# A change to a kernel

A Trainium2 kernel in raw Bass. Each change is traced through the code before it is run; then its result is given, and at the end why.

## The inputs

From the reference program:

~~~python
D_MODEL = 1024
BATCH = 1
SEQ = 512
DEPTH = 2
MEM_LEN = 256
EPS = 1e-6
N_EVEN = (DEPTH + 1) // 2
N_ODD = DEPTH // 2
HEAD_DIM = 64
SWA_Q_HEADS = (D_MODEL // 2) // HEAD_DIM
SWA_KV_HEADS = SWA_Q_HEADS // 4
WINDOW = 128
SWA_Q_COLS = SWA_Q_HEADS * HEAD_DIM
SWA_KV_COLS = SWA_KV_HEADS * HEAD_DIM
SWA_COLS = SWA_Q_COLS + 2 * SWA_KV_COLS
RWKV_HEADS = (D_MODEL // 2) // HEAD_DIM
RWKV_WIDTH = RWKV_HEADS * HEAD_DIM
RWKV_DECAY_RANK = 64
RWKV_A_RANK = 64
RWKV_GATE_RANK = 128
RWKV_COLS = 3 * RWKV_WIDTH + RWKV_DECAY_RANK + RWKV_A_RANK + RWKV_GATE_RANK
RWKV_LN_EPS = 64e-5
EVEN_IN_COLS = SWA_COLS + RWKV_COLS
EVEN_MIX_WIDTH = SWA_Q_COLS + RWKV_WIDTH
GLA_HEADS = 4
GLA_KEY_WIDTH = D_MODEL // 2
GLA_VAL_WIDTH = D_MODEL
GLA_DK = GLA_KEY_WIDTH // GLA_HEADS
GLA_DV = GLA_VAL_WIDTH // GLA_HEADS
GLA_GATE_RANK = 16
GLA_GATE_NORM = 16.0
GLA_CHUNK = 64
ODD_IN_COLS = 2 * GLA_KEY_WIDTH + 2 * GLA_VAL_WIDTH + GLA_GATE_RANK
XA_HEADS = 4
XA_HEAD_DIM = 128
~~~

The reference program's inputs, by name, type and shape:

~~~text
x: float32 [1, 512, 1024]
mem: float32 [1, 256, 1024]
norm_mix: float32 [2, 1024]
norm_xattn: float32 [2, 1024]
norm_moe: float32 [2, 1024]
norm_final: float32 [1024]
ev_w_in: float32 [1, 1024, 2560]
ev_sinks: float32 [1, 8]
ev_mu: float32 [1, 1792]
ev_w0: float32 [1, 512]
ev_w2: float32 [1, 64, 512]
ev_a0: float32 [1, 512]
ev_a2: float32 [1, 64, 512]
ev_g2: float32 [1, 128, 512]
ev_k_k: float32 [1, 512]
ev_k_a: float32 [1, 512]
ev_r_k: float32 [1, 8, 64]
ev_lnx_w: float32 [1, 512]
ev_lnx_b: float32 [1, 512]
ev_w_out: float32 [1, 1024, 1024]
od_w_in: float32 [1, 1024, 3088]
od_gate_up: float32 [1, 16, 512]
od_gate_b: float32 [1, 512]
od_onorm: float32 [1, 256]
od_w_out: float32 [1, 1024, 1024]
mem_norm: float32 [1024]
mem_wk: float32 [1024, 512]
mem_wv: float32 [1024, 512]
xa_wq: float32 [2, 1024, 512]
xa_wo: float32 [2, 512, 1024]
moe_w_group: float32 [2, 1024, 4]
moe_b_group: float32 [2, 4]
moe_w_expert: float32 [2, 1024, 32]
moe_b_expert: float32 [2, 32]
moe_w1: float32 [2, 32, 1024, 512]
moe_w3: float32 [2, 32, 1024, 512]
moe_w2: float32 [2, 32, 512, 1024]
~~~

## The kernel

This version passes the check below. Parts that the changes do not touch are left out, as marked.

~~~python
from contextlib import ExitStack
import concourse.bass as bass
from concourse import mybir
from concourse.alu_op_type import AluOpType as ALU
F32 = mybir.dt.float32
I32 = mybir.dt.int32
U32 = mybir.dt.uint32
ACT = mybir.ActivationFunctionType
AX = mybir.AxisListType
P = 128
SEQ, D, MEM = 512, 1024, 256
KD = D // P
TT = SEQ // P
MT = MEM // P
HD = 64
CH = 128
# ... lines 17 to 22 stand in the diff
GATE_NORM = 16.0
NEG = -1e30
# ... lines 25 to 40 left out
LOADS = [("ev_kvx", 0), ("ev_q", 2), ("ev_k", 1), ("ev_r", 2), ("ev_v", 0), ("ev_o0", 1), ("ev_o1", 0),
# ... lines 42 to 53 left out
SCORES_AT, TURN_AT, PV_AT, SUM_AT = (1, 6, 12, 18), (5, 11, 17, 22), (6, 12, 18, 23), (8, 11)
MEM_BANK = (0, 1, 4, 5)
# ... lines 56 to 62 stand in the diff
TURN_BANK = (0, 2, 3, 0)
def use_of(name):
# ... lines 65 to 71 left out
class Steps:
    def __init__(self, eng, sem):
        self.eng, self.sem, self.n, self.base = eng, sem, 0, 0
    def did(self, ins):
        ins.then_inc(self.sem, 1)
        self.n += 1
    def settle(self):
        self.eng.wait_ge(self.sem, self.base + self.n)
    def then(self, ins):
        self.did(ins)
        self.settle()
# ... lines 83 to 88 left out
def halves(ap, l):
    blocks = ap.rearrange("p (b h w) -> p b h w", h=2, w=1 << l)
    return blocks[:, :, 0, :], blocks[:, :, 1, :]
def trunk(nc, a, hrows, out):
    with ExitStack() as ctx:
        KB = 1024
        cursor = [16512]
        def sb(name, shape, dt=F32, at=None):
            size = 4
            for n in shape[1:]:
                size *= n
            if at is None:
                at = cursor[0]
                cursor[0] += -(-size // 32) * 32
            return nc.alloc_sbuf_tensor_at(name, shape, dt, offset=at, align_bytes=4)
        XT = sb("XT", [P, KD, SEQ])
        HT_AT = cursor[0]
        HT = sb("HT", [P, KD, SEQ])
        RING = cursor[0]
# ... lines 108 to 110 left out
        WORK = cursor[0]
        cursor[0] += 72 * KB
        ident = sb("ident", [P, P])
        ones = sb("ones", [P, P])
        pair = sb("pair", [P, P])
        tri = sb("tri", [P, 2, P])
        level = sb("level", [P, LEVELS, P])
# ... lines 118 to 141 left out
        S3 = RING + 48 * KB
        sqT = sb("sqT", [P, 4, SEQ], at=S3)
        skT = sb("skT", [P, 5 * P], at=S3 + 8 * KB)
        sv = sb("sv", [P, 5, P], at=S3 + 8 * KB + 2560)
        smask = sb("smask", [P, 2, 2 * P], at=S3 + 14 * KB)
        sp = sb("sp", [P, 8, 2 * P], at=S3 + 16 * KB)
        spT = sb("spT", [P, 16 * P], at=S3 + 24 * KB)
        AR = sb("AR", [P, 4, 2, CH], at=S3)
        BT = sb("BT", [P, 4, CH], at=S3 + 4 * KB)
        KT = sb("KT", [P, 4, CH], at=S3 + 6 * KB)
        TOK = sb("TOK", [P, 4, 512], at=S3 + 8 * KB)
# ... lines 153 to 160 stand in the diff
        Us = sb("Us", [P, 4, 2, HD], at=HT_AT + 4 * KB)
        CS = sb("CS", [P, 4, CH], at=HT_AT + 6 * KB)
        Dp = sb("Dp", [P, 4, CH], at=WORK + 60 * KB)
        Em = sb("Em", [P, 4, CH], at=WORK + 62 * KB)
        Sn = sb("Sn", [P, 4, 2, HD], at=WORK + 64 * KB)
        Fm = sb("Fm", [P, 4, P], at=HT_AT)
        Sd = sb("Sd", [P, 4, P], at=HT_AT + 2 * KB)
        VC = sb("VC", [P, 4, CH], at=WORK + 68 * KB)
        Ep = sb("Ep", [P, 4, CH], at=WORK + 70 * KB)
        Epp = Dp
        GG = sb("GG", [P, 4, SEQ], at=RING + 40 * KB)
        KN = sb("KN", [P, 4, SEQ], at=S3 + 32 * KB)
        CS0 = sb("CS0", [P, 4, CH], at=S3 + 40 * KB)
        Dp0 = sb("Dp0", [P, 4, CH], at=S3 + 42 * KB)
        Em0 = sb("Em0", [P, 4, CH], at=WORK + 68 * KB)
        kmul = sb("kmul", [P, 2, SEQ], at=S3 + 44 * KB)
        RH = sb("RH", [P, 4, CH], at=WORK + 56 * KB)
        mid = small[:, 0, 0:4]
        pc = small[:, 1, 0:4]
        fc = small[:, 2, 0:4]
        fp = small[:, 8, 0:4]
# ... lines 182 to 250 left out
        nit, nitf = tab("nit", [P, 2], I32), tab("nitf", [P, 2])
        bei, bef = tab("bei", [P, NBLK], I32), tab("bef", [P, NBLK])
        idx = tab("idx", [P, NPAIR], I32)
# ... lines 254 to 266 left out
        ps = ctx.enter_context(nc.psum_tensor("ps", [P, 8, 512], F32))
        s = {n: ctx.enter_context(nc.semaphore(n)) for n in (
            "v_step", "a_step", "g_step",
            "ident_in", "consts", "gain_in", "par_in", "brow_in", "par_turned", "par_ready", "row_root", "row_diag", "x_turned", "lora_in",
            "xt_ready", "sq_ready", "scaled_a", "scaled_v", "og_silu", "sq_added", "sum_ready", "rstd_ready", "h_ready", "proj_done", "proj_taken", "res_done",
# ... lines 272 to 278 stand in the diff
            "hh_half", "wr_in", "mx_in", "mx_sq", "mx_added", "mx_sum", "mx_root", "mx_rs", "logit_done", "lt_in",
            "plan_v", "plan_a", "plan_p", "plan_g", "slot_hot", "rows_made", "slots_in", "h_turned", "h_taken", "h_stored",
# ... lines 281 to 288 left out
        def _(sp):
# ... lines 290 to 306 left out
            for h, name in enumerate(("ev_o0", "ev_o1")):
                w = a["ev_w_out"][0][:, 512 * h:512 * h + 512]
                dst = W8[dict(LOADS)[name]]
                sources[name] = [(dst[0:64, 0:4, :], w[0:256, :].rearrange("(j d) n -> d j n", d=HD)),
                                 (dst[64:128, 0:4, :], w[256:512, :].rearrange("(j d) n -> d j n", d=HD)),
                                 (dst[:, 4:8, :], w[512:1024, :].rearrange("(k p) n -> p k n", p=P))]
            def load(name):
                slot, _, former = use_of(name)
                if former:
                    sp.wait_ge(s[former[0]], former[1])
                for dst, src in sources[name]:
                    if len(dst.shape) == 3 and len(src.shape) == 2:
                        src = src.rearrange("(k p) n -> p k n", p=P)
                    sp.dma_start(dst, src).then_inc(w_loaded[slot], 16)
# ... lines 321 to 376 left out
            dst = out[0].rearrange("(t p) d -> t p d", p=P)
            for t in range(TT):
                sp.wait_ge(s["f_taken"], t + 1)
                sp.dma_start(dst[t], osb[:, t, :]).then_inc(s["out_stored"], 16)
            sp.wait_ge(s["out_stored"], 16 * TT)
        @block.gpsimd
        def _(pool):
# ... lines 384 to 400 left out
            for l in range(LEVELS):
                h = 1 << l
                half = level[:, l, :].rearrange("p (b h w) -> p b h w", h=2, w=h)[:, :, 1, :]
# ... lines 404 to 417 left out
            def even():
                def from_middle(c, t, CS=CS, Dp=Dp):
                    pool.wait_ge(s["ck_scan"], c + 1)
                    pool.sem_inc(s["go"], 1)
                    g.tensor_tensor(CS[:, :, :], CS[:, :, :], mid.unsqueeze(2).broadcast_to([P, 4, CH]), ALU.subtract).then_inc(s["ck_mid"], 1)
                    pool.wait_ge(s["ck_mid"], c + 1)
                    pool.sem_inc(s["go"], 1)
                    g.tensor_tensor(Dp[:, :, :], CS[:, :, :], SGt[:, :, t], ALU.subtract).then_inc(s["ck_cs"], 1)
# ... lines 426 to 429 left out
                def mask_keys(c, i):
                    q, r = SCORES[i]
                    part = MK[:, 2 * q:2 * q + 2, r, :, :].rearrange("p j x t -> p j (x t)")
# ... lines 433 to 442 stand in the diff
                for c in range(NCH):
                    t = slice((c + 1) * CH, (c + 2) * CH)
                    following = c + 1 < NCH
                    pool.wait_ge(s["ck_el"], c + 1)
                    pool.wait_ge(s["ck_y_in"], c + 1)
# ... lines 448 to 471 stand in the diff
                acc = squares[:, 0, :]
# ... lines 473 to 478 left out
            def odd():
                for c in range(NCH):
# ... lines 481 to 483 left out
                    g.tensor_tensor(yh, yh, grs[:, :, :].unsqueeze(2).broadcast_to([P, 4, 2, CH]), ALU.mult).then_inc(s["g_half"], 1)
# ... lines 485 to 531 left out
        def _(act):
# ... lines 533 to 545 left out
            for name, (c0, k) in PARAMS.items():
                if name == "norm_mix":
                    continue
                src = a[name]
                while len(src.shape) > 1:
                    src = src.rearrange({2: "a b -> (a b)", 3: "a b c -> (a b c)"}[len(src.shape)])
                act.dma_start(prow[c0:c0 + k, :], src.rearrange("(r p) -> r p", p=P)).then_inc(s["par_in"], 16)
# ... lines 553 to 560 left out
            def norm(src, squares, width):
                for k in range(KD):
                    sc.activation(squares[:, k, :], src[:, k, :], ACT.Square).then_inc(s["sq_ready"], 1)
                n["norm"] += 1
                factor(width)
            def scaled(dst, squares, weight, first, step=1):
                for k in range(KD):
                    act.wait_ge(s["xt_ready"], n["xt"] - 7 + k)
                    if k % step == 0:
                        sc.activation(dst[:, k, :], XT[:, k, :], ACT.Copy, scale=col(weight, first + k)).then_inc(s["scaled_a"], 1)
# ... lines 571 to 584 left out
            def inverse_root(dst, src, count, eps, sem=None, value=None):
# ... lines 586 to 592 left out
            def take(dst, src=None, last=True, func=ACT.Copy, **k):
                act.wait_ge(s["proj_done"], n["proj"] + 1)
                if src is None:
                    src = ps[:, n["proj"] % 2, :]
# ... lines 597 to 600 left out
            def even():
# ... lines 602 to 607 left out
                def swa_pt(b):
                    act.wait_ge(s["sm_turned"], b + 1)
                    sc.activation(spT[:, :].rearrange("p (b n) -> p b n", b=4), ps[:, 4:8, :], ACT.Copy).then_inc(s["sm_pt"], 1)
                def swa_out(b):
                    act.wait_ge(s["sm_pv"], b + 1)
                    sc.activation(SO[:, :, b * P:b * P + P], ps[:, 2, :].rearrange("p (j q) -> p j q", j=4), ACT.Copy).then_inc(s["sm_out"], 1)
# ... lines 614 to 625 left out
                def gate_tile(j):
                    act.wait_ge(s["gate_done"], j + 1)
                    sc.activation(GG[:, j, :], ps[:, 3, :], ACT.Copy).then_inc(s["gate_in"], 1)
# ... lines 629 to 631 left out
                def decays(c, CS=CS, Dp=Dp, Em=Em):
# ... lines 633 to 636 left out
                    sc.activation(pc, mid, ACT.Exp, scale=-DECAY).then_inc(s["ck_exp"], 1)
# ... lines 638 to 688 left out
                def turned(c, k):
                    act.wait_ge(s["ck_turned"], 4 * c + k + 1)
                    sc.activation(TOK[:, k, :], ps[:, TURN_BANK[k], :], ACT.Copy).then_inc(s["ck_tok"], 1)
                for c in range(NCH):
                    for k in range(4):
                        turned(c, k)
                    for i, (q, r) in enumerate(SCORES):
                        act.wait_ge(s["ck_kmat"], 4 * c + i + 1)
                        sc.activation(MK[:, 2 * q:2 * q + 2, r, :, :].rearrange("p j x t -> p j (x t)"),
# ... lines 698 to 710 stand in the diff
                    sc.activation(Us[:, :, :, :].rearrange("p j r v -> p (j r v)"), ps[:, 0, :], ACT.Copy).then_inc(s["u_in"], 1)
                    act.wait_ge(s["ck_y"], c + 1)
                    sc.activation(HT[:, 4:8, c * CH:c * CH + CH], ps[:, 3, :].rearrange("p (j t) -> p j t", j=4),
                                  ACT.Copy).then_inc(s["ck_y_in"], 1)
# ... lines 715 to 717 left out
                inverse_root(At[:, :, :], ps[:, 4:8, :], HD, 1).then_inc(s["post_a"], 1)
# ... lines 719 to 721 left out
                for q in range(4):
                    st.then(sc.activation(memT[:, 2 * q:2 * q + 2, :], ps[:, MEM_BANK[q], :].rearrange("p (k t) -> p k t", k=2), ACT.Copy))
                norm(memT, memN, MEM)
                n["xt"] += 8
            def cross(L):
# ... lines 727 to 744 left out
                def take_turned(h):
                    act.wait_ge(s["sm_turned"], off + h + 1)
                    sc.activation(xpT[h][:, :, :], ps[:, 2:4, :], ACT.Copy).then_inc(s["sm_pt"], 1)
# ... lines 748 to 760 left out
                for h in range(4):
                    act.wait_ge(s["sm_pv"], 4 + 4 * L + h + 1)
                    sc.activation(xo[:, h, :], ps[:, (n["proj"] + h) % 2, :], ACT.Copy).then_inc(s["sm_out"], 1)
                n["xt"] += 8
            def odd():
# ... lines 766 to 782 left out
                def take_keys(c):
                    act.wait_ge(s["g_turned"], c + 1)
                    sc.activation(gkt[:, :], ps[:, 7, :], ACT.Copy).then_inc(s["g_tok"], 1)
# ... lines 786 to 796 left out
                for c in range(NCH):
# ... lines 798 to 800 left out
                    sc.activation(HT[:, :, c * CH:c * CH + CH], y, ACT.Copy).then_inc(s["g_sq"], 1)
# ... lines 802 to 808 left out
            def moe(L, pairs):
                for k in range(KD):
                    act.wait_ge(s["xt_ready"], n["xt"] - 7 + k)
                    sc.activation(HT[:, k, :], XT[:, k, :], ACT.Copy, scale=col("norm_moe", 8 * L + k)).then_inc(s["mx_in"], 1)
# ... lines 813 to 816 left out
                sc.activation(LT[0:NR, :], ps[0:NR, 4, :], ACT.Copy).then_inc(s["lt_in"], 1)
# ... lines 818 to 837 left out
                def take_hidden(b, i):
                    act.wait_ge(s["hh_done"], i * 2 + (pairs * 2 + (b + L + 3)))
                    sc.activation(hs[b][:, :].rearrange("p (k q) -> p k q", k=4), ps[:, 2 + b, :].rearrange("p (q k) -> p k q", k=4), ACT.Copy).then_inc(s["hs_in"], 1)
# ... lines 841 to 876 left out
        def _(pe):
            te = nc.tensor
            n = {"proj": 0, "norm": 0, "xt": 8, "added": 0}
            def mm(o, l, r, first=True, last=True):
                return te.matmul(o, l, r, start=first, stop=last)
# ... lines 882 to 885 left out
            te.transpose(ps[:, 0, 0:16], prow[0:16, :], ident[0:16, 0:16]).then_inc(s["par_turned"], 1)
# ... lines 887 to 925 left out
            def weights(name):
                slot, loaded, _ = use_of(name)
# ... lines 928 to 942 left out
            def even():
                pe.wait_ge(s["xt_ready"], 1)
                pe.wait_ge(s["row_diag"], 1)
                mm(ps[:, 7, :], ones[:, :], rs[:, :]).then_inc(s["sum_ready"], 1)
# ... lines 947 to 949 left out
                for j in range(2):
                    o = 256 + j * P
                    for k in range(KD):
                        if j == 0:
                            normed(k)
                        if j == 1 and k == 4:
# ... lines 956 to 958 left out
                            mm(ps[:, 2, P:P + 80], ones[0:1, :], brow[0:1, :]).then_inc(s["par_turned"], 1)
# ... lines 960 to 962 left out
                def lora_tile(i):
# ... lines 964 to 969 left out
                    mm(ps[:, LORA_BANK[i], :], lora[q, 0, j * P:j * P + P], X2[q, 0, :]).then_inc(s["lora_done"], 1)
# ... lines 971 to 1020 left out
                def sum_keys(j):
# ... lines 1022 to 1026 left out
                    mm(ps[:, 3 - j % 2, :], pair[:, :], Vt[:, j, :]).then_inc(s["pre_p"], 1)
                def gate_tile(j):
                    if j:
                        pe.wait_ge(s["gate_in"], j)
                    mm(ps[:, 3, :], lora[:, 1, j * P:j * P + P], X2[:, 1, :]).then_inc(s["gate_done"], 1)
                def attend(half):
                    if half in SCORES_AT:
                        scores(SCORES_AT.index(half))
                    if half in PV_AT:
                        pv(PV_AT.index(half))
# ... lines 1037 to 1042 left out
                    if half in TURN_AT:
                        turn(TURN_AT.index(half))
                    if half in GATE_AT:
                        gate_tile(GATE_AT.index(half))
                half = 0
                for name in ("ev_k", "ev_r", "ev_v"):
                    slot = weights(name)
                    for j in range(4):
                        pe.wait_ge(s["proj_taken"], n["proj"] - 1)
                        for k in range(KD):
# ... lines 1053 to 1055 left out
                            ins = mm(bank(), W8[slot][:, k, j * P:j * P + P], HT[:, k, :], k == 0, k == KD - 1)
                        n["proj"] += 1
                        ins.then_inc(s["proj_done"], 1)
                def part(o, l, r, first):
                    return te.matmul(o, l, r, start=first, stop=False, skip_group_check=True)
                def score(lt, q, sem):
                    for j in (2 * q, 2 * q + 1):
                        for r in range(2):
                            rr = slice(64 * r, 64 * r + 64)
                            ins = mm(ps[:, 4 + 2 * q + r, 256 * (j % 2):256 * (j % 2) + 256], lt[rr, j, :],
                                     AR[rr, j, :, :].rearrange("p x t -> p (x t)"))
                            if j == 2 * q + 1:
# ... lines 1068 to 1076 stand in the diff
                    score(KT, 1, "ck_kmat")
                    score(KT, 0, "ck_kmat")
                def turn_chunk(c, k):
                    src = (AR[:, :, 0, :], BT[:, :, :], KT[:, :, :], VC[:, :, :])[k]
                    for j in range(4):
                        ins = te.transpose(ps[:, TURN_BANK[k], j * P:j * P + P], src[:, j, :], ident[:, :])
# ... lines 1083 to 1093 left out
                pe.wait_ge(s["proj_taken"], n["proj"])
                pe.wait_ge(s["sm_out"], 4)
# ... lines 1096 to 1154 stand in the diff
                        for j in range(4):
                            part(ps[:, 1, j * P:j * P + P], TOK[:, 2, j * P:j * P + P], TOK[:, 3, j * P:j * P + P], j == 0)
                    for j in range(4):
                        for r in range(2):
                            h = 64 * (2 * j + r)
                            part(ps[64 * r:64 * r + 64, 3, j * P:j * P + P], TOK[:, 3, h:h + 64], MK[:, j, r, 1, :], False)
                    pe.wait_ge(s["u_in"], c + 1)
                    for j in range(4):
                        for r in range(2):
                            ins = part(ps[64 * r:64 * r + 64, 3, j * P:j * P + P], Us[:, j, r, :], MA[c % 2][:, j, r, 1, :], False)
                    ins.then_inc(s["ck_y"], 1)
                    if c + 1 < NCH:
                        for j in range(4):
                            ins = part(ps[:, 1, j * P:j * P + P], TOK[:, 1, j * P:j * P + P], Us[:, j, :, :].rearrange("p r v -> p (r v)"), False)
# ... lines 1169 to 1171 left out
                def half_tile(mt):
# ... lines 1173 to 1176 left out
                    for k in range(4):
                        ins = mm(ps[:, 2 + mt % 2, :], W8[slots[mt // 4]][:, k, P * (mt % 4):P * (mt % 4) + P], SO[:, k, :], k == 0, k == 3)
                    ins.then_inc(s["half_done"], 1)
                def head_sums(src):
                    for j in range(4):
                        ins = mm(ps[:, 4 + j, :], pair[:, :], src(j))
# ... lines 1183 to 1196 left out
                pe.wait_ge(s["ck_y_in"], NCH + 1)
                pe.wait_ge(s["bonus_in"], 4)
# ... lines 1199 to 1293 left out
            def odd():
# ... lines 1295 to 1354 left out
                pe.wait_ge(s["g_out"], NCH // 2)
                pe.wait_ge(s["g_sq"], 2 * NCH)
# ... lines 1357 to 1362 left out
                pe.wait_ge(s["g_out"], NCH)
                pe.wait_ge(s["g_tok"], NCH - 1)
# ... lines 1365 to 1505 left out
        def _(dve):
            st = Steps(dve, s["v_step"])
            ve = nc.vector
            n = {"norm": 0, "xt": 8}
            def bcast(ap, shape):
                return ap.broadcast_to(shape)
# ... lines 1512 to 1523 left out
            def norm(src, dst, width, gain, first):
                n["norm"] += 1
                dve.wait_ge(s["rstd_ready"], n["norm"] - 1)
                for k in range(KD):
                    ve.scalar_tensor_tensor(dst[:, k, :], src[:, k, :], col(gain, first + k), rs[:, 0:width], ALU.mult, ALU.mult).then_inc(s["h_ready"], 1)
# ... lines 1529 to 1536 left out
            def take(dst, i, parts=P):
                dve.wait_ge(s["proj_done"], i + 1)
                dve.wait_ge(s["proj_taken"], i)
                ve.tensor_tensor(dst, ps[0:parts, i % 2, :], rs[0:parts, :], ALU.mult).then_inc(s["proj_taken"], 1)
            def even():
# ... lines 1542 to 1552 left out
                def begin_softmax(b):
                    dve.wait_ge(s["sm_scored"], b + 1)
                    dve.wait_ge(s["sm_turned"], b)
                    st.then(ve.scalar_tensor_tensor(sp[:, :, :], ps[:, 4:8, :].rearrange("p b (h k) -> p (b h) k", h=2), HD ** -0.5,
                                                    bcast(smask[:, min(b, 1), :].unsqueeze(1), [P, 8, 2 * P]), ALU.mult, ALU.add))
# ... lines 1558 to 1561 left out
                def end_softmax(b):
# ... lines 1563 to 1565 left out
                    ve.tensor_tensor(sp[:, :, :], sp[:, :, :], bcast(srec.unsqueeze(2), [P, 8, 2 * P]), ALU.mult).then_inc(s["sm_norm"], 1)
                tiles = [X2[:, 0, :], X2[:, 1, :]] + [t[:, j, :] for t in (Kt, Rt, Vt) for j in range(4)]
                def shift(i):
# ... lines 1569 to 1579 stand in the diff
                def bound_sum(j):
                    dve.wait_ge(s["pre_p"], j + 1)
# ... lines 1582 to 1586 left out
                cumulate(first, CS0)
# ... lines 1588 to 1621 left out
                dve.wait_ge(s["ck_exp"], 1)
                ve.tensor_tensor(AR[:, :, 1, :], Rt[:, :, first], Ep[:, :, :], ALU.mult)
                ve.tensor_tensor(AR[:, :, 0, :], KKt[:, :, first], Dp0[:, :, :], ALU.mult)
                ve.tensor_tensor(BT[:, :, :], At[:, :, first], Em0[:, :, :], ALU.mult)
# ... lines 1626 to 1656 stand in the diff
                    dve.wait_ge(s["bonus_sum"], j + 1)
                    ve.tensor_tensor(Vt[:, j, :], ps[:, BONUS_BANK[j], :], Vt[:, j, :], ALU.mult).then_inc(s["bonus_in"], 1)
                    dve.wait_ge(s["bonus_in"], j + 1)
                    ve.scalar_tensor_tensor(Vt[:, j, :], Vt[:, j, :], col("ev_lnx_b", j), GG[:, j, :], ALU.add, ALU.mult)
# ... lines 1661 to 1700 stand in the diff
                        st.then(ve.tensor_tensor(Sf, Sf, bcast(fp.unsqueeze(2), [P, 4, P]), ALU.mult))
                        dve.wait_ge(s["ck_sd"], c + 1)
# ... lines 1703 to 1708 left out
                ve.scalar_tensor_tensor(HT[:, 4:8, :], ps[:, 4:8, :], -1.0 / HD, HT[:, 4:8, :], ALU.mult, ALU.add).then_inc(s["post_v"], 1)
# ... lines 1710 to 1727 left out
            def cross(L):
# ... lines 1729 to 1738 left out
                def weigh(h):
# ... lines 1740 to 1742 left out
                    ve.tensor_tensor(xp[:, h % 2, :, :], xp[:, h % 2, :, :], bcast(srec[:, q].unsqueeze(2), [P, 4, MEM]), ALU.mult).then_inc(s["sm_norm"], 1)
# ... lines 1744 to 1756 left out
            def odd():
# ... lines 1758 to 1768 left out
                def mask(c):
                    dve.wait_ge(s["g_mat"], c + 1)
                    ve.tensor_tensor(gat[:, :, :], ps[:, 6, :].rearrange("p (h t) -> p h t", h=4),
                                     bcast(tri[:, 1, :].unsqueeze(1), [P, 4, CH]), ALU.mult).then_inc(s["g_masked"], 1)
# ... lines 1773 to 1785 left out
                ve.tensor_tensor(cs, cs, bcast(mids, [P, 4 * NCH, CH]), ALU.subtract).then_inc(s["g_cs"], 1)
# ... lines 1787 to 1804 left out
                for c in range(NCH):
                    if c:
                        mask(c)
                    if c + 1 < NCH:
                        dve.wait_ge(s["g_added"], c + 1)
                        st.then(ve.tensor_tensor(gsn[:, :, :], ps[:, 4:6, :].rearrange("p b (h v) -> p (b h) v", h=2), gsn[:, :, :], ALU.add))
                        ve.tensor_tensor(gsn[:, :, :], gsn[:, :, :], bcast(gnext[:, :, c:c + 1], [P, 4, 256]), ALU.mult).then_inc(s["g_state"], 1)
# ... lines 1812 to 1816 left out
            def moe(L, pairs):
# ... lines 1818 to 1833 left out
                ve.tensor_tensor(gex[:, :, :], groups, bcast(gm[:, :].unsqueeze(2), [P, TT, NG]), ALU.subtract).then_inc(s["plan_v"], 1)
# ... lines 1835 to 1851 left out
                ve.tensor_tensor(dv[:, :].unsqueeze(2), e8[:, :, 1:2], e8[:, :, 0:1], ALU.subtract).then_inc(s["plan_v"], 1)
# ... lines 1853 to 1858 left out
                ve.tensor_tensor(hot[:, :, :, :].rearrange("p t j c -> p (t j) c"), bcast(io[:, 0:BLK].unsqueeze(1), [P, 8, BLK]),
                                 bcast(nm[:, :, :].rearrange("p t j -> p (t j)").unsqueeze(2), [P, 8, BLK]), ALU.is_equal).then_inc(s["slot_hot"], 1)
# ... lines 1861 to 1971 left out
~~~

## The check

Each version is built for the chip and then run in the instruction-level simulator with its race detector on. The run must end, and the outputs must be finite and agree with the reference within bounds. A version can fail by a data race, a semaphore race, a deadlock, NaN or inf, wrong values, a read of memory that it has not written, or a refusal by the build. The simulator fills memory that was never written with NaN and refuses most reads of bytes that still belong to an earlier tile.

## Change 1, to the kernel above

~~~diff
--- before.py
+++ after.py
@@ -17,6 +17,8 @@
 NCH = SEQ // CH
 LEVELS = 7
 SQUARE = 5
+CORNER = 6
+IX, IV, IU = 4 * LEVELS, 4 * (LEVELS - 1), 2 * (LEVELS - 1)
 EPS = 1e-6
 GN_EPS = 64e-5
 DECAY = 0.6065306597126334
@@ -56,7 +58,8 @@
 SQUARES_ADDED = (1, KD, KD, KD, KD, KD)
 LOGITS_AT = (3, 5, 7)
 X_ORDER = (7, 1, 2, 3, 4, 5, 6, 0)
-BONUS_BANK = (7, 6, 5, 7)
+BONUS_BANK = (7, 3, 7, 3)
+INVERSE_BANK = ((2, 6), (4, 5))
 GATE_AT = (16, 17, 19, 20)
 LORA_BANK = (2, 3, 4, 5, 6, 7, 2, 3)
 SCORES = [(1, 0), (1, 1), (0, 0), (0, 1)]
@@ -153,8 +156,7 @@
         MA = [sb(f"MA{b}", [P, 4, 2, 2, CH], at=(S3 + 16 * KB, RING + 32 * KB)[b]) for b in range(2)]
         MK = sb("MK", [P, 4, 2, 2, CH], at=S3 + 24 * KB)
         XI = [sb(f"XI{r}", [P, 4, CH], at=S3 + (32 + 8 * r) * KB) for r in range(2)]
-        XJ = [sb(f"XJ{r}", [P, 4, CH], at=S3 + (34 + 8 * r) * KB) for r in range(2)]
-        TL = [sb(f"TL{r}", [P, 4, CH], at=S3 + (36 + 8 * r) * KB) for r in range(2)]
+        XJ = [[sb(f"XJ{r}_{b}", [P, 4, CH], at=S3 + (34 + 8 * r + 2 * b) * KB) for r in range(2)] for b in range(2)]
         UL = [sb(f"UL{r}", [P, 4, CH], at=S3 + (38 + 8 * r) * KB) for r in range(2)]
         AKV = sb("AKV", [P, 512], at=HT_AT)
         WT = sb("WT", [P, 4, CH], at=HT_AT + 2 * KB)
@@ -272,7 +274,7 @@
             "sm_scored", "sm_max", "sm_exp", "sm_norm", "sm_turned", "sm_pt", "sm_pv", "sm_out",
             "shifted", "lora_done", "lora_taken", "kk_max", "pre_a", "pre_p", "post_v", "post_a", "post_p", "gate_done", "gate_in", "bonus_sum", "bonus_p", "bonus_in", "half_done", "half_in",
             "ck_scan", "ck_mid", "ck_cs", "ck_rh", "ck_sn", "ck_exp", "ck_el", "ck_vc", "ck_turned", "ck_tok", "ck_mat", "ck_masked", "ck_kmat", "ck_kraw", "ck_kmask", "ck_sd", "ck_y", "ck_y_in", "ck_s",
-            "iv_tl", "iv_tr", "iv_u", "iv_ul", "iv_v", "iv_x", "akv_done", "akv_in", "wt_done", "wt_in", "u_done", "u_in",
+            "iv_id", "iv_j", "iv_u", "iv_ul", "iv_v", "iv_x", "akv_done", "akv_in", "wt_done", "wt_in", "u_done", "u_in",
             "og_in", "g_cs", "g_exp", "g_scaled", "g_turned", "g_tok", "g_mat", "g_masked", "g_y", "g_sq", "g_sum", "g_ln", "g_rs",
             "g_added", "g_state", "g_half", "g_out",
             "mem_in", "mem_turned", "gup_in",
@@ -433,10 +435,6 @@
                     pool.wait_ge(s["ck_kraw"], 4 * c + i + 1)
                     g.tensor_tensor(part, part, tri[:, :, :].rearrange("p x t -> p (x t)").unsqueeze(1).broadcast_to([P, 2, 2 * CH]),
                                     ALU.mult).then_inc(s["ck_kmask"], 1)
-                def mask_level(c, l):
-                    pool.wait_ge(s["iv_u"], c * (2 * LEVELS - 2) + 2 * (l - 1))
-                    g.tensor_tensor(TL[1][:, :, :], MA[c % 2][:, :, 1, 0, :],
-                                    level[:, l, :].unsqueeze(1).broadcast_to([P, 4, CH]), ALU.mult).then_inc(s["iv_tr"], 1)
                 from_middle(0, slice(0, CH), CS0, Dp0)
                 pool.wait_ge(s["shifted"], 14)
                 values(0)
@@ -448,24 +446,19 @@
                     g.tensor_copy(RH[:, :, :], AR[:, :, 1, :]).then_inc(s["ck_rh"], 1)
                     mask_keys(c, 0)
                     mask_keys(c, 1)
-                    mask_level(c, 2)
                     mask_keys(c, 2)
                     mask_keys(c, 3)
-                    mask_level(c, 3)
                     if following:
                         from_middle(c + 1, t)
                         values(c + 1)
-                    mask_level(c, 4)
                     if following:
                         pool.wait_ge(s["ck_kmat"], 4 * c + 4)
                         pool.wait_ge(s["ck_rh"], c + 1)
                         pool.wait_ge(s["ck_exp"], c + 2)
                         g.tensor_tensor(AR[:, :, 1, :], Rt[:, :, t], Ep[:, :, :], ALU.mult)
-                    mask_level(c, 5)
                     if following:
                         g.tensor_tensor(AR[:, :, 0, :], KKt[:, :, t], Epp[:, :, :], ALU.mult)
                         g.tensor_tensor(BT[:, :, :], At[:, :, t], Em[:, :, :], ALU.mult)
-                    mask_level(c, 6)
                     if following:
                         g.tensor_tensor(KT[:, :, :], Kt[:, :, t], Em[:, :, :], ALU.mult).then_inc(s["ck_el"], 1)
             def add_squares(i, squares, width=SEQ):
@@ -698,13 +691,17 @@
                                       ps[:, 4 + 2 * q + r, :].rearrange("p (j n) -> p j n", j=2), ACT.Copy).then_inc(s["ck_kraw"], 1)
                     for l in range(1, LEVELS):
                         for r in range(2):
-                            act.wait_ge(s["iv_u"], c * (2 * LEVELS - 2) + (2 * l + r - 1))
+                            act.wait_ge(s["iv_u"], c * IU + (2 * l + r - 1))
                             sc.activation(UL[r][:, :, :].rearrange("p j t -> p (j t)"), ps[:, r, :], ACT.Copy).then_inc(s["iv_ul"], 1)
-                        if l == 2:
+                        if l == 3:
                             act.wait_ge(s["akv_done"], c + 1)
                             sc.activation(AKV[:, :], ps[:, 3, :], ACT.Copy).then_inc(s["akv_in"], 1)
-                        if l == 3 and c + 1 < NCH:
+                        if l == 4 and c + 1 < NCH:
                             decays(c + 1)
+                        if l == 5 and c + 1 < NCH:
+                            for r in range(2):
+                                sc.activation(XJ[(c + 1) % 2][r][:, :, :], ident[:, :].unsqueeze(1).broadcast_to([P, 4, CH]),
+                                              ACT.Copy).then_inc(s["iv_id"], 1)
                     act.wait_ge(s["wt_done"], c + 1)
                     sc.activation(WT[:, :, :].rearrange("p j t -> p (j t)"), ps[:, 2, :], ACT.Copy).then_inc(s["wt_in"], 1)
                     act.wait_ge(s["u_done"], c + 1)
@@ -1068,9 +1065,11 @@
                                 ins.then_inc(s[sem], 1)
                 def score_beta(c):
                     pe.wait_ge(s["ck_el"], c + 1)
+                    if c:
+                        pe.wait_ge(s["iv_x"], c * IX - 2)
                     score(BT, 1, "ck_mat")
                     if c:
-                        pe.wait_ge(s["iv_x"], c * (2 * LEVELS))
+                        pe.wait_ge(s["iv_x"], c * IX)
                     score(BT, 0, "ck_mat")
                 def score_keys(c):
                     pe.wait_ge(s["ck_masked"], 4 * c + 4)
@@ -1096,59 +1095,66 @@
                 open_chunk(0)
                 for c in range(NCH):
                     pe.wait_ge(s["ck_tok"], c * 4 + 4)
+                    XN, MA_ = XJ[c % 2], MA[c % 2]
                     for l in range(1, LEVELS):
                         for r in range(2):
-                            k = 2 * (l - 1) + r
-                            pe.wait_ge(s["iv_x"], c * (2 * LEVELS) + (k + 1))
-                            pe.wait_ge(s[("iv_tl", "iv_tr")[r]], c * (LEVELS - 1) + l)
                             if c and l == 1 and r == 1:
                                 pe.wait_ge(s["ck_sd"], c)
                             for j in range(4):
-                                ins = mm(ps[:, r, j * P:j * P + P], TL[r][:, j, :], XI[r][:, j, :])
+                                if j % 2 == 0:
+                                    pe.wait_ge(s["iv_x"], c * IX + 4 * (l - 1) + 2 * r + j // 2 + 1)
+                                ins = mm(ps[:, r, j * P:j * P + P], MA_[:, j, r, 0, :], XI[r][:, j, :])
                             ins.then_inc(s["iv_u"], 1)
                         if l == 1:
                             pe.wait_ge(s["ck_kraw"], 4 * c + 4)
                         if c == NCH - 1 and l <= 4:
                             pe.wait_ge(s["bonus_p"], l)
+                            if l == 3:
+                                pe.wait_ge(s["bonus_in"], 1)
                             if l == 4:
-                                pe.wait_ge(s["bonus_in"], 1)
+                                pe.wait_ge(s["akv_in"], c + 1)
                             mm(ps[:, BONUS_BANK[l - 1], :], pair[:, :], KKt[:, l - 1, :]).then_inc(s["bonus_sum"], 1)
-                        if c == NCH - 1 and l == SQUARE:
-                            pe.wait_ge(s["bonus_in"], 3)
-                        if l == 2:
+                        if l == 3:
                             pe.wait_ge(s["ck_kmask"], 4 * c + 4)
+                            if c == NCH - 1:
+                                pe.wait_ge(s["bonus_in"], 2)
                             for j in range(4):
                                 for r in range(2):
                                     h = 64 * (2 * j + r)
                                     ins = mm(ps[:, 3, h:h + 64], MK[:, j, r, 0, :], TOK[:, 3, h:h + 64])
                             ins.then_inc(s["akv_done"], 1)
                         for r in range(2):
-                            k = 2 * (l - 1) + r
-                            pe.wait_ge(s["iv_ul"], c * (2 * LEVELS - 2) + (k + 1))
+                            pe.wait_ge(s["iv_ul"], c * IU + 2 * (l - 1) + r + 1)
+                            if l == CORNER:
+                                pe.wait_ge(s["iv_j"], 4 * c + 2 * r + 2)
                             for j in range(4):
                                 if l == SQUARE:
-                                    mm(ps[:, 5 + r, j * HD:j * HD + HD], XJ[r][:, j, :], halves(UL[r][:, j, :], l)[0])
-                                ins = mm(ps[:, (2, 4)[r], j * HD:j * HD + HD], UL[r][:, j, :], halves(XJ[r][:, j, :], l)[1])
-                            ins.then_inc(s["iv_v"], 1)
+                                    mm(ps[:, 5 + r, j * 32:j * 32 + 32], XN[r][:, j, :], UL[r][:, j, 0:32])
+                                half_bank = INVERSE_BANK[r][0 if l == SQUARE else j // 2]
+                                ins = mm(ps[:, half_bank, j * HD:j * HD + HD], UL[r][:, j, :], halves(XN[r][:, j, :], l)[1])
+                                if j % 2:
+                                    ins.then_inc(s["iv_v"], 1)
                     if c + 1 < NCH:
                         score_beta(c + 1)
-                    pe.wait_ge(s["iv_x"], (c + 1) * (2 * LEVELS))
+                    pe.wait_ge(s["iv_x"], (c + 1) * IX)
                     for j in range(4):
                         for r in range(2):
                             h = 64 * (2 * j + r)
-                            ins = mm(ps[64 * r:64 * r + 64, 2, j * P:j * P + P], TOK[:, 0, h:h + 64], XJ[r][:, j, :])
+                            ins = mm(ps[64 * r:64 * r + 64, 2, j * P:j * P + P], TOK[:, 0, h:h + 64], XN[r][:, j, :])
                     ins.then_inc(s["wt_done"], 1)
                     pe.wait_ge(s["akv_in"], c + 1)
                     for j in range(4):
                         for r in range(2):
                             h = 64 * (2 * j + r)
-                            part(ps[:, 0, h:h + 64], XJ[r][:, j, :], AKV[:, h:h + 64], h == 0)
+                            part(ps[:, 0, h:h + 64], XN[r][:, j, :], AKV[:, h:h + 64], h == 0)
                     pe.wait_ge(s["wt_in"], c + 1)
                     pe.wait_ge(s["ck_sn"], c + 1)
                     for j in range(4):
                         ins = part(ps[:, 0, j * P:j * P + P], WT[:, j, :], Sn[:, j, :, :].rearrange("p r v -> p (r v)"), False)
                     ins.then_inc(s["u_done"], 1)
                     pe.wait_ge(s["ck_rh"], c + 1)
+                    if c + 1 == NCH:
+                        pe.wait_ge(s["bonus_in"], 4)
                     for j in range(4):
                         part(ps[:, 3, j * P:j * P + P], Sn[:, j, :, :].rearrange("p r v -> p (r v)"), RH[:, j, :], j == 0)
                     if c + 1 < NCH:
@@ -1569,11 +1575,12 @@
                     dst = tiles[i]
                     dve.wait_ge(s["proj_taken"], i + 1 if i < 2 else i + 7)
                     ve.tensor_tensor(dst[:, 1:SEQ], dst[:, 1:SEQ], shf[:, i % 2, 0:SEQ - 1], ALU.add).then_inc(s["shifted"], 1)
-                def cumulate(t, CS=CS):
-                    for j in range(4):
+                def cumulate(t, CS=CS, which=range(4)):
+                    for j in which:
                         ins = ve.tensor_tensor_scan(CS[:, j, :], ones[:, :], SGt[:, j, t], 0.0, ALU.mult, ALU.add)
-                    st.then(ins)
-                    ve.tensor_copy(mid.unsqueeze(2), CS[:, :, CH // 2 - 1:CH // 2]).then_inc(s["ck_scan"], 1)
+                    if j == 3:
+                        st.then(ins)
+                        ve.tensor_copy(mid.unsqueeze(2), CS[:, :, CH // 2 - 1:CH // 2]).then_inc(s["ck_scan"], 1)
                 def raw_keys(j):
                     dve.wait_ge(s["shifted"], 3 + j)
                     return ve.tensor_scalar(KKt[:, j, :], Kt[:, j, :], col("ev_k_k", j), None, ALU.mult)
@@ -1626,31 +1633,40 @@
                 ve.tensor_tensor(KT[:, :, :], Kt[:, :, first], Em0[:, :, :], ALU.mult).then_inc(s["ck_el"], 1)
                 shift(12)
                 shift(13)
-                def flat(x):
-                    return x[:, :, :].rearrange("p j t -> p (j t)")
-                def masked(dst, c, r, l):
-                    return ve.tensor_tensor(dst[:, :, :], MA[c % 2][:, :, r, 0, :], bcast(level[:, l, :].unsqueeze(1), [P, 4, CH]), ALU.mult)
+                mask = level[:, :, :].bitcast(I32)
+                def flat(x, h):
+                    return x[:, 2 * h:2 * h + 2, :].rearrange("p j t -> p (j t)")
+                def placed(dst, src, l, h):
+                    w = 1 << l
+                    out = dst[:, 2 * h:2 * h + 2, :].rearrange("p j (b h w) -> p j b h w", h=2, w=w)[:, :, :, 1, :]
+                    valid = mask[:, l, :].rearrange("p (b h w) -> p b h w", h=2, w=w)[:, :, 1, :]
+                    return ve.copy_predicated(out, bcast(valid.unsqueeze(1), [P, 2, P // (2 * w), w]),
+                                              src.rearrange("p (j b w) -> p j b w", j=2, w=w))
                 Sf = Sn[:, :, :, :].rearrange("p j r v -> p j (r v)")
                 def begin_inverse(c):
+                    for i, (q, r) in enumerate(SCORES):
+                        dve.wait_ge(s["ck_mat"], 4 * c + i + 1)
+                        ve.tensor_tensor(MA[c % 2][:, 2 * q:2 * q + 2, r, :, :].rearrange("p j x t -> p j (x t)"),
+                                         ps[:, 4 + 2 * q + r, :].rearrange("p (j n) -> p j n", j=2),
+                                         bcast(tri[:, :, :].rearrange("p x t -> p (x t)").unsqueeze(1), [P, 2, 2 * CH]),
+                                         ALU.mult).then_inc(s["ck_masked"], 1)
+                    dve.wait_ge(s["ck_masked"], 4 * c + 4)
+                    if c:
+                        dve.wait_ge(s["iv_id"], 2 * c)
+                    else:
+                        for r in range(2):
+                            st.did(ve.tensor_copy(XJ[0][r][:, :, :], bcast(ident[:, :].unsqueeze(1), [P, 4, CH])))
+                        st.settle()
                     for r in range(2):
-                        for q in (1, 0):
-                            dve.wait_ge(s["ck_mat"], 4 * c + SCORES.index((q, r)) + 1)
-                            ve.tensor_tensor(MA[c % 2][:, 2 * q:2 * q + 2, r, :, :].rearrange("p j x t -> p j (x t)"),
-                                             ps[:, 4 + 2 * q + r, :].rearrange("p (j n) -> p j n", j=2),
-                                             bcast(tri[:, :, :].rearrange("p x t -> p (x t)").unsqueeze(1), [P, 2, 2 * CH]),
-                                             ALU.mult).then_inc(s["ck_masked"], 1)
-                        dve.wait_ge(s["ck_masked"], 4 * c + 2 * r + 2)
-                        if c:
-                            dve.wait_ge(s["u_done"], c)
-                        st.then(masked(XJ[r], c, r, 0))
-                        st.then(ve.tensor_tensor(XJ[r][:, :, :], XJ[r][:, :, :], bcast(ident[:, :].unsqueeze(1), [P, 4, CH]), ALU.add))
-                        ve.transpose(flat(XI[r]), flat(XJ[r])).then_inc(s["iv_x"], 1)
-                        masked(TL[r], c, r, 1).then_inc(s[("iv_tl", "iv_tr")[r]], 1)
-                        if c and r == 0:
-                            dve.wait_ge(s["ck_exp"], c + 1)
-                            st.then(ve.tensor_tensor(fp, fc, pc, ALU.mult))
-                            st.then(ve.tensor_tensor(Fm[:, :, :], bcast(pair[:, :].unsqueeze(1), [P, 4, P]),
-                                                     bcast(fp.unsqueeze(2), [P, 4, P]), ALU.mult))
+                        st.then(ve.copy_predicated(XJ[c % 2][r][:, :, :], bcast(mask[:, 0, :].unsqueeze(1), [P, 4, CH]), MA[c % 2][:, :, r, 0, :]))
+                        for h in range(2):
+                            ve.transpose(flat(XI[r], h), flat(XJ[c % 2][r], h)).then_inc(s["iv_x"], 1)
+                def state_factor(c):
+                    dve.wait_ge(s["ck_exp"], c + 1)
+                    dve.wait_ge(s["u_done"], c)
+                    st.then(ve.tensor_tensor(fp, fc, pc, ALU.mult))
+                    st.then(ve.tensor_tensor(Fm[:, :, :], bcast(pair[:, :].unsqueeze(1), [P, 4, P]),
+                                             bcast(fp.unsqueeze(2), [P, 4, P]), ALU.mult))
                 def weighted_keys(j):
                     ve.scalar_tensor_tensor(KKt[:, j, :], Rt[:, j, :], col("ev_r_k", j), Kt[:, j, :], ALU.mult, ALU.mult).then_inc(s["bonus_p"], 1)
                 def bonus(j):
@@ -1661,40 +1677,37 @@
                 begin_inverse(0)
                 for c in range(NCH):
                     following = slice((c + 1) * CH, (c + 2) * CH)
-                    dve.wait_ge(s["ck_exp"], c + 1)
-                    st.then(ve.tensor_copy(fc.unsqueeze(2), Ep[:, :, CH - 1:CH]))
                     if c + 1 == NCH:
                         dve.wait_ge(s["ck_el"], NCH)
                         dve.wait_ge(s["ck_vc"], NCH)
-                        weighted_keys(0)
-                        weighted_keys(1)
+                        for j in range(4):
+                            weighted_keys(j)
                     for l in range(1, LEVELS):
-                        k = 2 * (l - 1)
+                        for r in range(2):
+                            for h in range(2):
+                                dve.wait_ge(s["iv_v"], c * IV + 4 * (l - 1) + 2 * r + (2 if l == SQUARE else h + 1))
+                                got = ps[:, INVERSE_BANK[r][0 if l == SQUARE else h], 128 * h:128 * h + 128]
+                                if l == CORNER:
+                                    ve.tensor_copy(XJ[c % 2][r][0:64, 2 * h:2 * h + 2, 64:128],
+                                                   got[0:64, :].rearrange("p (j w) -> p j w", j=2)).then_inc(s["iv_x"], 1)
+                                elif l == SQUARE:
+                                    ve.tensor_copy(XI[r][32:64, 2 * h:2 * h + 2, 0:32],
+                                                   ps[32:64, 5 + r, 64 * h:64 * h + 64].rearrange("p (j w) -> p j w", j=2)).then_inc(s["iv_x"], 1)
+                                    placed(XJ[c % 2][r], got, l, h).then_inc(s["iv_j"], 1)
+                                else:
+                                    st.then(placed(XJ[c % 2][r], got, l, h))
+                                    ve.transpose(flat(XI[r], h), flat(XJ[c % 2][r], h)).then_inc(s["iv_x"], 1)
+                        if l == 1 and c + 1 < NCH:
+                            dve.wait_ge(s["ck_exp"], c + 1)
+                            st.then(ve.tensor_copy(fc.unsqueeze(2), Ep[:, :, CH - 1:CH]))
+                            cumulate(following, which=(0, 1))
                         if l == 2 and c + 1 < NCH:
-                            cumulate(following)
-                        if l == 1 and c + 1 == NCH:
-                            weighted_keys(2)
-                            weighted_keys(3)
-                        if 2 <= l <= 5 and c + 1 == NCH:
-                            bonus(l - 2)
-                        if l + 1 < LEVELS:
-                            dve.wait_ge(s["iv_u"], c * (2 * LEVELS - 2) + (k + 1))
-                            masked(TL[0], c, 0, l + 1).then_inc(s["iv_tl"], 1)
-                        for r in range(2):
-                            dve.wait_ge(s["iv_v"], c * (2 * LEVELS - 2) + (k + r + 1))
-                            dve.wait_ge(s["iv_x"], c * (2 * LEVELS) + (k + r + 1))
-                            w = 1 << l
-                            if l == SQUARE:
-                                o = halves(flat(XI[r]), l)[0]
-                                st.then(ve.tensor_tensor(o, ps[:, 5 + r, 0:256].rearrange("p (b w) -> p b w", w=w), o, ALU.add))
-                            o = halves(flat(XJ[r]), l)[1]
-                            ins = ve.tensor_tensor(o, ps[:, (2, 4)[r], 0:256].rearrange("p (b w) -> p b w", w=w), o, ALU.add)
-                            if l < SQUARE:
-                                st.then(ins)
-                                ins = ve.transpose(flat(XI[r]), flat(XJ[r]))
-                            ins.then_inc(s["iv_x"], 1)
+                            cumulate(following, which=(2, 3))
+                        if l <= 4 and c + 1 == NCH:
+                            bonus(l - 1)
                     if c + 1 < NCH:
                         begin_inverse(c + 1)
+                        state_factor(c + 1)
                         dve.wait_ge(s["ck_s"], c + 1)
                         ve.tensor_tensor(Sd[:, :, :], ps[:, 1, :].rearrange("p (j n) -> p j n", j=4), Fm[:, :, :], ALU.mult).then_inc(s["ck_sd"], 1)
                         dve.wait_ge(s["ck_sn"], c + 1)
~~~

### Trace

1. Hunks in order.
- Constants: `CORNER = 6`, `IX, IV, IU` = 28, 24, 12.
- `BONUS_BANK` becomes (7,3,7,3); `INVERSE_BANK` is ((2,6),(4,5)).
- Buffers: `TL` goes and `XJ[b][r]` is doubled.
- Semaphores: `iv_tl`, `iv_tr` become `iv_id`, `iv_j`.
- Pool: `mask_level` and its `iv_u` waits go.
- ACT: AKV copy at l=3, `decays` at l=4, identity into the next `XJ` at l=5.
- PE: `score_beta` waits, unmasked `MA_` as operand, V split over banks, bonus and AKV waits.
- DVE: `cumulate(which)`, `placed` with `copy_predicated`, new `begin_inverse`, `state_factor`, level loop.

2. Addresses. `XI` is at S3+32/40 KB, `XJ[0]` at 34/42, `XJ[1]` at 36/44, `UL` at 38/46, each 2 KB. They are disjoint. `XJ[0][1]` covers `Dp0`, which DVE last reads before the first `ck_el`. `XJ[1][1]` covers `kmul`, where TL[1] stood; ACT writes it at l=5 of chunk 0, far behind the preparation.

3. `iv_x` count. `begin_inverse` gives 2·2=4; levels 1 to 4 give 16 (total 20); level 5 gives four `XI` copies (24); level 6 four `XJ` copies (28). This equals IX. PE's wait is `c * IX + 4 * (l - 1) + 2 * r + j // 2 + 1`: l=1 waits 1..4, l=3 waits 9..12, l=6 waits 21..24. `iv_v` is 4 per level over 6 levels = 24, and `iv_u`, `iv_ul` are 12. `iv_j` is 4 per chunk. All agree.

4. Does dropping the level mask keep the arithmetic? U = MAᵀ·XI and V = ULᵀ·XJ = XJ·MA·XJ. With XJ block diagonal, the pair block of V is X0·MA01·X1, whatever stands elsewhere in MA. `placed` writes only where the level mask is nonzero, so the rest of XJ stays zero. V columns are `halves(...)[1]`, 64 per j, and `got` at 128h..128h+128 in `INVERSE_BANK[r][h]` covers j=2h and 2h+1. The copy replaces an addition onto zeros, and matches if `level` holds 1 at its set entries. The lines filling `level` after `half` are partly left out; nothing printed contradicts that.

5. Level 5. `mm(ps[:, 5 + r, j * 32...], XN, UL[:, j, 0:32])` is Vᵀ, columns 0..31. Rows 32:64 go to `XI[32:64, ..., 0:32]`, the transposed corner of the first 64-block. The second 64-block's XI corner is not set. Does level 6 need it? Only V rows 0:64 are taken, which use XI columns 0:64, so it is not needed. The right factor XJ columns 64:128 need the [64:96, 96:128] corner, which `placed` supplies under `iv_j`. Level 6 copies rows 0:64, columns 64:128. This closes.

6. `XJ` hazards. At l<5 DVE writes XJ half h after `iv_v` h+1, when j=2h, 2h+1 have been read; the other half is disjoint. At l=5 XJ is used twice per j and both halves share one bank, and DVE waits for `2` of that r. At l=6 PE waits `iv_j` 4c+2r+2, after both placements of r. The corner copy overlaps the footprint of level 5's placement; `iv_v` at level 6 follows `iv_j` through PE, so it is ordered. Same-engine placement then transpose is settled by `st.then`, as the Trainium skill's VectorE page asks for a same-engine read after write.

7. PSUM banks, since any two engines on a bank and quadrant collide by the PSUM page. Levels 1..4 use V banks 2,6,4,5. PE finishes both U stages before V of l, and U of r=1 waits the fourth `iv_x` of the prior level, so every bank was read. Level 5 writes 2 and 5 for r=0, 4 and 6 for r=1: bank 5's level-4 reader ended at `iv_x` 20. Level 6 r=0 writes 2 and 6: bank 6's corner read ended at 24, and bank 2's by `iv_j` 2. Level 6 r=1 writes 4 and 5: `iv_j` 4 and `iv_x` 22. At l=1 `ck_kraw` frees 4 to 7 and `ck_tok` frees 2.

8. `score_beta(c)` writes 6, 7 first after `c * IX - 2`: for c=1 that is 26, the r=0 half-1 read of bank 6. Banks 4, 5 wait for 28. Bank 7 has no bonus before the last chunk. `SCORES` order (1,0),(1,1),(0,0),(0,1) matches both `ck_mat` increments and the new loop's i+1.

9. Bonus, c=3. l=1 uses bank 7; l=2 bank 3, free after `ck_tok`; l=3 bank 7 after `bonus_in` 1. AKV at l=3 takes bank 3 after `bonus_in` 2; l=4 bank 3 after `akv_in` 4; y takes bank 3 after `bonus_in` 4. Can it deadlock? DVE runs `bonus(1)` at the end of its level 2, and needs only `bonus_sum` 2, issued before V of l=2. ACT takes AKV after its level-3 UL copies. No cycle. The keys' `KKt` overwrite follows `ck_el` NCH.

10. Identity fill. ACT writes `XJ[(c+1)%2]` at chunk c, l=5, after `iv_u` of that level. PE read that buffer last in chunk c-1's WT and U products, which complete before. DVE waits `iv_id` 2c: for c=1, 2; for c=3, 6. For c=0 DVE copies both identities and settles.

11. Removed Pool waits. `mask_level(c, 2)` implied that PE had passed `ck_tok`, so turns had read AR, BT, KT, VC. Now `from_middle(c + 1)` waits `ck_scan` c+2, which DVE gives at l=2 after `iv_v`, which PE gives after `ck_tok`. `values` and the three rewrites come later on that queue. Ordered. No wait in the loop asked for `iv_tr` or `iv_tl` any more.

12. `cumulate` split. l=1 scans j=0,1 after `ck_exp` c+1; l=2 scans 2,3, settles on the last one, then copies `mid`. VectorE is a strict FIFO by the skill's PSUM page, so the earlier scans are behind that settle, and level 2's `iv_v` waits also fall between. `fc` is copied at l=1 and settled; ACT rewrites `Ep` at l=4 behind later `iv_x`. `CS` sits in HT, whose projection readers are done.

13. `state_factor(c+1)` waits `u_done` c+1 before writing `Fm` over `AKV`; PE read AKV before that increment. PE's `u_done` needs `iv_x` 28(c+1), given before `begin_inverse(c+1)`, and `score_beta(c+1)`, which needs `ck_el` c+2, available after ACT's `decays` at l=4. No cycle. The next AKV write follows PE's `ck_sd` wait at l=1.

14. Legality. `copy_predicated` takes one PSUM or SBUF source plus an SBUF int32 mask, both starting at partition 0; shapes for l=1 are [P,2,32,2] on all three. Partition slices start at 0 and 32. VectorE reads of PSUM are allowed and outputs are SBUF.

15. Weighing. No fault is met in the printed lines. The riskiest new access is level 6 reusing banks 2, 4, 5, 6 and XJ, closed by `iv_j` 4c+2r+2 together with `iv_x` 21..24. The remaining risk is the unseen fill of `level` and the builder's view of `copy_predicated`. The forecast is a pass.

Verdict before the run: it passes the check (chance of passing: 82 in 100).

### Result

The version passed the check. It also gave the right result on a Trainium2 chip.

## Why change 1 passed

A near version failed with a data race:

~~~text
PsumBankConflict: PSUM bank conflict (core 0): DVE READ(ps) and the earlier PE WRITE(ps) both use PSUM bank 2, partitions 0-31, and nothing orders them: the earlier instruction is PE instruction #440 and engine DVE is only synchronized with PE instructions through #438.
Prior Instruction I-2775 :  PE Matmult out=[dt.float32@ps_set+1216:[[4096, 128], [1, 64]]] in=[dt.float32@XJ0_0_97_set+386:[[512, 128], [4, 32], [1, 2]], dt.float32@UL0_101_set+384:[[512, 128], [1, 128]]] start_tensor_calc=True stop_tensor_calc=True tile_size=(128, 128) tile_position=(0, 0)  update:S[iv_v]++1
[cut]
~~~

From that version to this one (the hunks that bear on the fault; 4 others are left out):

~~~diff
--- before.py
+++ after.py
@@ -59,5 +59,6 @@
 LOGITS_AT = (3, 5, 7)
 X_ORDER = (7, 1, 2, 3, 4, 5, 6, 0)
-BONUS_BANK = (7, 6, 5, 7)
+BONUS_BANK = (7, 3, 7, 3)
+INVERSE_BANK = ((2, 6), (4, 5))
 GATE_AT = (16, 17, 19, 20)
 LORA_BANK = (2, 3, 4, 5, 6, 7, 2, 3)
@@ -1126,5 +1131,6 @@
                                 if l == SQUARE:
                                     mm(ps[:, 5 + r, j * 32:j * 32 + 32], XN[r][:, j, :], UL[r][:, j, 0:32])
-                                ins = mm(ps[:, (2, 4)[r], j * HD:j * HD + HD], UL[r][:, j, :], halves(XN[r][:, j, :], l)[1])
+                                half_bank = INVERSE_BANK[r][0 if l == SQUARE else j // 2]
+                                ins = mm(ps[:, half_bank, j * HD:j * HD + HD], UL[r][:, j, :], halves(XN[r][:, j, :], l)[1])
                                 if j % 2:
                                     ins.then_inc(s["iv_v"], 1)
@@ -1673,14 +1681,14 @@
                         dve.wait_ge(s["ck_el"], NCH)
                         dve.wait_ge(s["ck_vc"], NCH)
-                        weighted_keys(0)
-                        weighted_keys(1)
+                        for j in range(4):
+                            weighted_keys(j)
                     for l in range(1, LEVELS):
                         for r in range(2):
                             for h in range(2):
-                                dve.wait_ge(s["iv_v"], c * IV + 4 * (l - 1) + 2 * r + h + 1)
-                                got = ps[:, (2, 4)[r], 128 * h:128 * h + 128]
+                                dve.wait_ge(s["iv_v"], c * IV + 4 * (l - 1) + 2 * r + (2 if l == SQUARE else h + 1))
+                                got = ps[:, INVERSE_BANK[r][0 if l == SQUARE else h], 128 * h:128 * h + 128]
                                 if l == CORNER:
                                     ve.tensor_copy(XJ[c % 2][r][0:64, 2 * h:2 * h + 2, 64:128],
-                                                   ps[0:64, (2, 4)[r], 128 * h:128 * h + 128].rearrange("p (j w) -> p j w", j=2)).then_inc(s["iv_x"], 1)
+                                                   got[0:64, :].rearrange("p (j w) -> p j w", j=2)).then_inc(s["iv_x"], 1)
                                 elif l == SQUARE:
                                     ve.tensor_copy(XI[r][32:64, 2 * h:2 * h + 2, 0:32],
~~~

The easiest place to break is the half-by-half reading of V. PE increments `iv_v` after j=1, while j=2 and j=3 of the same r are still to be written. DVE may then read at `h + 1`. `INVERSE_BANK = ((2, 6), (4, 5))` keeps this right: with `half_bank` chosen by `j // 2`, half 0 of r=0 lies in bank 2 and half 1 in bank 6. At `SQUARE` both halves share bank 2 (or 4), because banks 5 and 6 hold the corner product, so DVE waits for `2`.

The near version wrote `(2, 4)[r]` for every j and read after `h + 1`. Its message shows PE known only through #438, likely j=1, while #440 writes bank 2. Offset 1216 is 2·512 + 192, so j=3; `XJ0_0` at 386 with `[4, 32], [1, 2]` is l=1. The columns are disjoint, but the bank is one. The rule that decides is in the message (bank and partitions, not bytes) and in the Trainium skill's PSUM page: a different address in the same bank and quadrant still collides. The new `BONUS_BANK` takes the bonus off banks 5 and 6, so that V can use them. The new waits on `bonus_in` and `akv_in` guard banks 3 and 7, and the wait for `c * IX - 2` guards bank 6 before `score_beta` writes it.

The trace in hindsight. The forecast was right. Steps 6 and 7 decided it. Step 6 saw that at l=5 "both halves share one bank, and DVE waits for `2` of that r". Step 7 recounts correctly: `iv_x` 20, 24 and 22, `iv_j` 2 and 4. Neither says outright that at the other levels DVE reads half 0 while PE writes half 1, which only the two banks per r make safe. Step 15 named level 6 bank reuse as riskiest instead, so the near version's fault was covered only in part.

Step 4 rested on the partly left-out fill of `level`; the pass settles that doubt and the acceptance of `copy_predicated` in step 14. The chip result was right as well.

To carry over. When a consumer is released after part of a group of matmuls, check that the matmuls still to come write a different PSUM bank (or quadrant) from the part being read; disjoint columns are not enough. Where one bank must be shared, check that the wait covers the whole group.
